# A change to a kernel

A Trainium2 kernel in Tile for eight cores. Each change is traced through the code before it is run; then its result is given, and at the end why.

## The inputs

From the reference program:

~~~python
D_MODEL = 1024
BATCH = 1
SEQ = 256
DEPTH = 2
GRID_W = 64
CTX_LEN = 256
D_FF = 2816
FFN_RES = 0.5
N_MOD = 9
RMS_EPS = 1e-6
NA_HEADS = 8
NA_HEAD_DIM = 64
NA_WIDTH = NA_HEADS * NA_HEAD_DIM
NA_KH = 8
NA_KW = 16
SC_WIDTH = D_MODEL // 2
AB_IN = 3 * NA_WIDTH + 3 * SC_WIDTH
AB_OUT = NA_WIDTH + SC_WIDTH
HY_WIDTH = D_MODEL
HY_EMB = 33
HY_BANDS = (HY_EMB - 1) // 2
HY_FFN = 64
HY_TARGET = 1e-2
HY_FAST_PCT = 0.3
HY_SLOW_PCT = 1.5
N_EVEN = (DEPTH + 1) // 2
N_ODD = DEPTH // 2
kernel_name = 'hybrid_na_shortconv_hyena_dit'
_drawn_inputs = setup_float32
def setup_float32(seed: int = 0) -> dict:
    key = jax.random.key(0)
    ks = jax.random.split(key, 26)
    f32 = jnp.float32
    nrm = lambda k, shape: jax.random.normal(k, shape, f32)
    lin = lambda k, shape, fan_in: nrm(k, shape) * fan_in ** -0.5
    return {
        'x': nrm(ks[0], (BATCH, SEQ, D_MODEL)),
        'c': nrm(ks[1], (BATCH, D_MODEL)),
        'ctx': nrm(ks[2], (BATCH, CTX_LEN, D_MODEL)),
        'c_ctx': nrm(ks[3], (D_MODEL,)),
        'w_mod': 0.5 * lin(ks[4], (DEPTH, D_MODEL, N_MOD * D_MODEL), D_MODEL),
        'b_mod': 0.02 * nrm(ks[5], (DEPTH, N_MOD * D_MODEL)),
        'norm_g': 1.0 + 0.05 * nrm(ks[6], (DEPTH, 6, D_MODEL)),
        'ffn_w_gate': lin(ks[7], (DEPTH, 2, D_MODEL, D_FF), D_MODEL),
        'ffn_w_up': lin(ks[8], (DEPTH, 2, D_MODEL, D_FF), D_MODEL),
        'ffn_w_down': lin(ks[9], (DEPTH, 2, D_FF, D_MODEL), D_FF),
        'ab_w_in': lin(ks[10], (N_EVEN, D_MODEL, AB_IN), D_MODEL),
        'na_rpb': 0.1 * nrm(ks[11], (N_EVEN, NA_HEADS, 2 * NA_KH - 1, 2 * NA_KW - 1)),
        'sc_conv_w': lin(ks[12], (N_EVEN, 3, SC_WIDTH), 3),
        'ab_w_out': lin(ks[13], (N_EVEN, AB_OUT, D_MODEL), AB_OUT),
        'hy_w_in': lin(ks[14], (N_ODD, D_MODEL, 3 * HY_WIDTH), D_MODEL),
        'hy_short_w': lin(ks[15], (N_ODD, 3, 3 * HY_WIDTH), 3),
        'hy_f_w1': lin(ks[16], (N_ODD, HY_EMB, HY_FFN), HY_EMB),
        'hy_f_b1': 0.02 * nrm(ks[17], (N_ODD, HY_FFN)),
        'hy_f_w2': lin(ks[18], (N_ODD, HY_FFN, HY_FFN), HY_FFN),
        'hy_f_b2': 0.02 * nrm(ks[19], (N_ODD, HY_FFN)),
        'hy_f_w3': lin(ks[20], (N_ODD, HY_FFN, HY_FFN), HY_FFN),
        'hy_f_b3': 0.02 * nrm(ks[21], (N_ODD, HY_FFN)),
        'hy_f_w4': lin(ks[22], (N_ODD, HY_FFN, 2 * HY_WIDTH), HY_FFN),
        'hy_sin_freq': 1.0 + 0.1 * nrm(ks[23], (N_ODD, HY_FFN)),
        'hy_bias': 0.5 * nrm(ks[24], (N_ODD, HY_WIDTH)),
        'hy_w_out': lin(ks[25], (N_ODD, HY_WIDTH, D_MODEL), HY_WIDTH),
    }
def setup_float32(seed=0):
    import zlib
    import numpy as np
    out = dict(_drawn_inputs(seed))
    spreads = {}
    factors = {'na_rpb': 31.813,
     'hy_f_b1': 5.879,
     'hy_f_b2': 5.167,
     'hy_f_b3': 6.319,
     'ctx': 8.0,
     'c_ctx': 5.461}
    for name, (base, spread) in spreads.items():
        noise = np.random.default_rng([zlib.crc32(name.encode()), seed]).standard_normal(out[name].shape)
        drawn = base * np.exp(spread * noise) if base else spread * noise
        out[name] = __import__('jax').numpy.asarray(drawn.astype(out[name].dtype))
    for name, factor in factors.items():
        out[name] = (out[name] * factor).astype(out[name].dtype)
    return out
def setup_inputs():
    return {k: jnp.asarray(v).astype(jnp.bfloat16) for k, v in setup_float32(0).items()}
~~~

## The kernel

This version passes the check below. Parts that the changes do not touch are left out, as marked.

~~~python
import math
import ml_dtypes
import numpy as np
import concourse.bass as bass
from concourse import mybir
BF = mybir.dt.bfloat16
F32 = mybir.dt.float32
ALU = mybir.AluOpType
AF = mybir.ActivationFunctionType
AX = mybir.AxisListType
GROUPS = [list(range(8))]
R8 = ("core_a", "core_b", "hbm")
D = 1024
EPS = 1e-6
# ... lines 15 to 28 left out
def _constants():
    p = np.arange(128)
    early = np.zeros((128, 256), np.float32)
    early[:, :128] = np.eye(128)
    early[:, 128:256] = 1.0 / D
    late = np.zeros((128, 128 + 128 + 2048), np.float32)
    qrev = (p // 64) * 64 + 63 - p % 64
    late[p, qrev] = 1.0
# ... lines 37 to 53 left out
    negt = -t.astype(np.float32).reshape(2, 128).T.copy()
    bf = lambda a: np.ascontiguousarray(a).astype(ml_dtypes.bfloat16)
    f = lambda a: np.ascontiguousarray(a).astype(np.float32)
    early = np.concatenate([bf(early).view(np.float32), np.pad(f(z), ((0, 95), (0, 0)))], axis=1)
    return early, bf(late), f(deltas), f(negt)
def kernel(tc, ins, outs):
    nc = tc.nc
    out = outs[0]
    V, S, T = nc.vector, nc.scalar, nc.tensor
    c_early, c_late, c_del, c_negt = [nc.inline_tensor(a, name=n) for n, a in zip(("k_early", "k_late", "k_del", "k_negt"), _constants())]
    pid = nc.partition_id()
    from contextlib import ExitStack
    es = ExitStack()
    with es:
        W = es.enter_context(tc.sbuf_pool(name="wts", bufs=1))
        P = es.enter_context(tc.sbuf_pool(name="work", bufs=2))
        PS = es.enter_context(tc.psum_pool(name="ps", bufs=2))
        def ps(tag, dt=F32):
            return PS.tile([128, 512] if dt == F32 else [128, 1024], dt, tag=tag, name="ps_" + tag, bufs=2 if tag in "my" else 1)
# ... lines 73 to 78 stand in the diff
            return nc.sync.dma_start(out=out, in_=in_)
        def bulk(out, in_):
            d = dma(out, in_)
            depth = 3 if len(big) < 12 else 2
# ... lines 83 to 88 stand in the diff
        cc_t = W.tile([128, 2], BF, name="cc_t")
        dma(out=cc_t[:, 0:1], in_=ins["c"].rearrange("o p -> p o"))
        dma(out=cc_t[:, 1:2], in_=ins["c_ctx"].rearrange("(p o) -> p o", o=1))
        wm = {}
        def load_mod(l, p0, p1, pieces=2):
            t = wm[l, p0] = P.tile([128, 3072], BF, name="wm", bufs=3)[:, 0 : (p1 - p0) * 1024]
            n = (p1 - p0) * 1024 // pieces
            for i in range(pieces):
                bulk(out=t[:, i * n : (i + 1) * n], in_=ins["w_mod"][l, :, p0 * 1024 + i * n : p0 * 1024 + (i + 1) * n])
        load_mod(0, 0, 2, 1)
        xt = [P.tile([128, 2, 1024], BF, tag="xt", name=n) for n in ("xt", "ct")]
        bulk(out=xt[0][:, 0], in_=ins["x"][0, 0:128])
        early32 = W.tile([128, 384], F32, name="early")
        dma(out=early32[:], in_=c_early[:, :])
        early = early32[:, 0:128].bitcast(BF)
        ident, ones = early[:, 0:128], early[:, 128:256]
        bmr = W.tile([72, 2, 128], BF, name="bmr")
        dma(out=bmr[:], in_=ins["b_mod"].rearrange("l (j p) -> j l p", p=128))
# ... lines 107 to 116 stand in the diff
            load_w(wu, "wu", "ffn_w_up", l, f)
        def load_d(l, f):
# ... lines 119 to 196 stand in the diff
        ST = ("A", "B")
        def bc(v, n):
            return v.unsqueeze(2).to_broadcast([128, v.shape[1], n])
        def exchange(kind, dst, src, pattern, stream):
            with tc.collective(replica_groups=GROUPS, shared_outs=[dst], sems=1, stream=stream) as cc:
                inc = cc.remote_dma_broadcast_einops(dst, src, remote_sem=cc.sems[0], **{kind: pattern})
                cc.wait_inc(cc.sems[0], inc, acquire=[dst])
# ... lines 204 to 207 left out
        mod = {}
        class ModGroup:
            def __init__(self, l, parts, ncol, stream):
                self.l, self.parts, self.ncol, self.stream = l, parts, ncol, stream
                self.lo, self.hi = parts[0][0], parts[-1][1]
                self.nb = (self.hi - self.lo) * 8
            def mm(self):
                l, nb, ncol = self.l, self.nb, self.ncol
                pm = ps("m")
                pmv = pm[:, 0 : nb * 2].rearrange("p (j c) -> p j c", c=2)
                for p0, p1 in self.parts:
# ... lines 219 to 227 stand in the diff
                V.tensor_reduce(out=tot[:].rearrange("p c j -> p (c j)"), in_=self.allp[:].rearrange("p r f -> p f r"), axis=AX.X, op=ALU.add)
                V.tensor_add(out=tot[:], in0=tot[:], in1=bmT[:, l, self.lo * 8 : self.hi * 8].unsqueeze(1).to_broadcast([128, ncol, nb]))
                for c in range(ncol):
                    for i in range(self.lo, self.hi):
                        mod[l, i, c] = tot[:, c, (i - self.lo) * 8 : (i - self.lo + 1) * 8]
        def vec_a(l, gi, i, c):
            t = W.tile([128, 8], F32, name=f"va{l}{i}{c}")
            V.scalar_tensor_tensor(out=t[:], in0=mod[l, i, c], scalar=1.0, in1=g_(l, gi), op0=ALU.add, op1=ALU.mult)
            return t
        def vec_w(l, gi, i, c, f):
            t = W.tile([128, 8], F32, name=f"vw{l}{i}{c}")
            V.scalar_tensor_tensor(out=t[:], in0=mod[l, i, c], scalar=f, in1=g_(l, gi), op0=ALU.mult, op1=ALU.mult)
            return t
        def rstd(k0, k1):
            S.activation(out=rr[:, k0:k1], in_=ssq[:, k0:k1], func=AF.Ln, bias=epst[:], scale=1.0 / D)
            S.activation(out=rr[:, k0:k1], in_=rr[:, k0:k1], func=AF.Exp, scale=-0.5)
# ... lines 244 to 247 left out
        def filter_prep():
            for nm, r in (("1", 33), ("2", 64), ("3", 64)):
                fwf[nm] = W.tile([r, 64], F32, name="fwf" + nm)
# ... lines 251 to 253 left out
        def filter_mm(i):
            nm = str(i + 1)
# ... lines 256 to 268 left out
        PIECES = ((128, 0, 256), (96, 256, 384))
        def down(pairs, stream):
            send = P.tile([128, 8, 8, 16], BF, name="send")
            for tag, b0, b1, eng in (("y", 0, 4, "act"), ("y", 4, 6, "dve"), ("u", 6, 8, "act")):
# ... lines 273 to 277 left out
                dst = send[:, :, b0:b1, :].rearrange("p s b t -> p b s t")
# ... lines 279 to 282 left out
            recv = P.tile([128, 8, 8, 16], BF, name="recv", bufs=3)
            exchange("rearrange", recv[:], send[:], "R p S b t -> S p R b t", stream)
            return recv
        class Ffn:
# ... lines 287 to 289 left out
            def G(self):
                self.g = [ps("g"), ps("h")]
                self.mm(self.g, wg[self.ly, self.f], (0, 1, 2))
                self.sg = P.tile([128, 384], F32, name="sg")
                self.a = P.tile([128, 384], BF, name="act")
            def mm(self, dst, w, chunks):
                for c in chunks:
                    o, m = CH[c]
                    for kb in range(8):
                        T.matmul(dst[c // 2][:m, c % 2 * 128 : c % 2 * 128 + 128], w[:, kb, o : o + m], self.hv(kb), start=(kb == 0), stop=(kb == 7))
            def U(self, chunks):
                if 0 in chunks:
                    self.u = [ps("u"), ps("v")]
                self.mm(self.u, wu[self.ly, self.f], chunks)
            def e(self, i):
                m, lo, hi = PIECES[i]
                gs = self.g[i][:m, 0 : hi - lo]
                if self.table == "silu":
# ... lines 308 to 315 stand in the diff
                S.activation(out=self.t[i], in_=self.t[i], func=AF.Exp, scale=-1.0)
            def sgm(self, i):
                m, lo, hi = PIECES[i]
                V.tensor_mul(out=self.sg[:m, lo:hi], in0=self.g[i][:m, 0 : hi - lo], in1=self.t[i])
            def act(self, i):
                m, lo, hi = PIECES[i]
                V.tensor_mul(out=self.a[:m, lo:hi], in0=self.u[i][:m, 0 : hi - lo], in1=self.sg[:m, lo:hi])
            def D(self):
                w = wd[self.ly, self.f]
                return down([(w[:m, c, :], self.a[:m, c * 128 : c * 128 + 128]) for c, (o, m) in enumerate(CH)], self.stream)
        class Chain:
            def __init__(self, recv, key, w, a, b, stream, last=False):
                self.recv, self.key, self.w, self.a, self.b, self.stream, self.last = recv, key, w, a, b, stream, last
            def R(self):
                yp = ps("m")
                yv = self.yv = yp[:, 0:128].rearrange("p (b t) -> p b t", b=8)
                for s in range(8):
                    T.matmul(yv, ident, self.recv[:, s], start=(s == 0), stop=(s == 7))
            def R2(self):
                self.sq = P.tile([128, 8, 16], BF, name="sq")
                S.activation(out=self.sq[:], in_=self.yv, func=AF.Square)
                self.yw = P.tile([128, 8, 16], F32, name="yw")
                V.tensor_mul(out=self.yw[:], in0=self.yv, in1=bc(self.w, 16))
# ... lines 339 to 346 left out
            def S1(self):
                self.r1 = self.sums(self.sq)
            def M(self):
                V.tensor_mul(out=self.yw[:], in0=self.yw[:], in1=self.r1)
            def N(self):
# ... lines 352 to 360 left out
            def A(self):
                self.xa = P.tile([128, 8, 16], F32, name="xa")
                V.tensor_mul(out=self.xa[:], in0=self.xn[:], in1=bc(self.a, 16))
            def Q(self):
                self.sq2 = P.tile([128, 8, 16], BF, name="sq2")
                S.activation(out=self.sq2[:], in_=self.xn[:], func=AF.Square)
            def S2(self):
                h = P.tile([128, 8, 16], BF, name="hsend")
                r2 = self.sums(self.sq2)
                V.tensor_mul(out=self.xa[:], in0=self.xa[:], in1=r2)
                V.tensor_add(out=h[:], in0=self.xa[:], in1=bc(self.b, 16))
                self.send(h)
            def send(self, h):
                self.hall = P.tile([128, 8, 8, 16], BF, tag="hall", name="hall", bufs=5)
# ... lines 375 to 387 stand in the diff
            F.l(1)
            F.sgm(0)
# ... lines 390 to 400 stand in the diff
                C.Q()
                C.A()
                C.S2()
            return F.D()
        def chain_all(C):
            C.R()
            C.R2()
            C.S1()
            C.M()
            C.N()
            if not C.last:
                C.Q()
                C.A()
                C.S2()
        fill(7)
        sc = W.tile([128, 2], BF, name="sc")
        ct_ = W.tile([128, 2], F32, name="ct_")
        S.activation(out=ct_[:], in_=cc_t[:], func=AF.Exp, scale=-1.0)
        V.tensor_scalar_min(out=ct_[:], in0=ct_[:], scalar1=3.0e38)
        S.activation(out=ct_[:], in_=ct_[:], func=AF.Ln, bias=1.0)
# ... lines 421 to 427 stand in the diff
        rr = W.tile([128, 4], F32, name="rr")
        def stat(k, eng):
            junk = P.tile([128, 1024], BF, tag="k2", name="junk", bufs=4)
            src = xt[k // 2][:, k % 2, :]
            if eng == "act":
                S.activation(out=junk[:], in_=src, func=AF.Square, accum_out=ssq[:, k : k + 1])
            else:
                V.scalar_tensor_tensor(out=junk[:], in0=src, scalar=1.0, in1=src, op0=ALU.mult, op1=ALU.mult, accum_out=ssq[:, k : k + 1])
# ... lines 436 to 442 left out
        def scale_x(k):
            xn = xns[k] = P.tile([128, 1024], BF, tag="k2", name="xn", bufs=4)
            V.tensor_scalar(out=xn[:], in0=xt[k // 2][:, k % 2, :], scalar1=rr[:, k : k + 1], scalar2=None, op0=ALU.mult)
# ... lines 446 to 453 left out
        def modulate(k):
            ht = h0[k] = P.tile([128, 8, 128], BF, tag="hall", name=f"h0{k}", bufs=5)
            c = k // 2
            for i, (lo, hi) in enumerate(XB):
                for b in range(lo, hi):
                    src, sv, bv = xT[k][i][:, (b - lo) * 128 : (b - lo) * 128 + 128], a1[c][:, b : b + 1], b1[c][:, b : b + 1]
# ... lines 460 to 467 left out
        V.tensor_copy(out=bmT[:], in_=pt[:, 0:144].rearrange("p (l j) -> p l j", l=2))
        V.tensor_copy(out=ngT[:], in_=pt[:, 144:240])
        fill(2)
        m0.reduce()
        a1 = [vec_a(0, 0, 1, c) for c in range(2)]
        b1 = [mod[0, 0, c] for c in range(2)]
        modulate(0)
        stat(1, "dve")
# ... lines 476 to 519 stand in the diff
        rest = W.tile([128, 4, 8, 16], F32, name="rest")
        V.tensor_copy(out=rest[:], in_=pt[:, 0:512].rearrange("p (b k q) -> p k b q", b=8, k=4))
# ... lines 522 to 675 stand in the diff
                if i == 0:
# ... lines 677 to 686 stand in the diff
        w4f = W.tile([64, 256], F32, name="w4f")
        V.tensor_copy(out=w4f[:], in_=w4[:].rearrange("p d c -> p (d c)"))
        fA = W.tile([128, 2, 128], BF, name="fA")
        fB = W.tile([128, 2, 128], BF, name="fB")
        ffs = {}
        def filt_mm(jb):
            pf = ps("m")
            T.matmul(pf[:, 0:256], hd[:, jb * 128 : jb * 128 + 128], w4f[:], start=True, stop=True)
# ... lines 695 to 705 left out
        def filt_dft():
            pk = ps("m")
            pkv = pk[:].rearrange("p (q c) -> p q c", q=4)
            for q in range(4):
                src = fA if q < 2 else fB
# ... lines 711 to 717 left out
        hdg = W.tile([128, 9, 128], BF, name="hdg")
        def hy_short():
            psw = ps("m", BF)
            T.transpose(psw[:, 0:9], hsr[:], ident[:9, :9])
            V.tensor_copy(out=hsw[:], in_=psw[:, 0:9])
            for k in range(9):
                V.tensor_scalar(out=hdg[:, k, :], in0=ident, scalar1=hsw[:, k : k + 1], scalar2=None, op0=ALU.mult)
# ... lines 725 to 748 stand in the diff
        w4v = vec_w(1, 1, 2, 0, 0.5)
        a5 = vec_a(1, 2, 4, 0)
        b5 = mod[1, 3, 0]
        w5 = vec_w(1, 3, 5, 0, 1.0)
        a6 = vec_a(1, 4, 7, 0)
# ... lines 754 to 806 stand in the diff
        V.tensor_mul(out=uu[:], in0=cv[2][:, 0:256], in1=x1s[:])
        x0s = W.tile([128, 256], F32, name="x0s")
        S.activation(out=x0s[:], in_=cv[0][:, 0:256], func=AF.Copy)
        pt = ps("m", BF)
        for h in range(2):
# ... lines 812 to 818 stand in the diff
                T.matmul(puv[:, q, :], fwdc[:, h, q * 128 : q * 128 + 128], uT[:, h, :], start=(h == 0), stop=(h == 1))
        PA = W.tile([128, 4, 128], BF, name="PA")
        PB = W.tile([128, 4, 128], BF, name="PB")
        V.tensor_mul(out=PA[:], in0=puv, in1=KA[:])
        V.tensor_mul(out=PB[:], in0=puv, in1=KB[:])
        zz = W.tile([128, 256], BF, name="zz")
        recv = {}
        for h in range(2):
            sl = slice(h * 128, h * 128 + 128)
# ... lines 828 to 836 left out
        r0 = run(f[0])
        c0 = Chain(r0, (0, 0), w6[:], None, None, "A", last=True)
        r1 = run(f[1], c0)
        c1 = Chain(r1, (0, 1), w6[:], None, None, "B", last=True)
# ... lines 841 to 858 left out
~~~

## The check

Each version is built for the chip and then run in the instruction-level simulator with its race detector on. The run must end, and the outputs must be finite and agree with the reference within bounds. A version can fail by a data race, a semaphore race, a deadlock, NaN or inf, wrong values, a read of memory that it has not written, or a refusal by the build. The simulator fills memory that was never written with NaN and refuses most reads of bytes that still belong to an earlier tile. Tile gives a tile its slot at its first write; tiles of one tag take their slots in the order in which the code first writes them, while other ready work may be reordered; a deadlock over slots is found when the kernel is built. The race detector takes semaphore waits and drains, with what follows from them, as order. Queue order serves between TensorE's matmuls and transposes, except in the row-tile case below; on another engine it does not order a compute instruction's write after an earlier compute instruction's read, whatever the distance. It also counts as data races, when nothing orders them, two engines on one PSUM bank and 32-partition quadrant, reads included; two matmuls from different row tiles of one tiling mode into one bank and quadrant; and two Pool instructions in which different Q7 cores both read or both write the same 16 partitions, the cores being counted from each operand's start partition. A wait on an engine's compute instruction covers its earlier compute instructions. Most reads of SBUF or PSUM bytes last written under another tensor's name are refused, padding included.

## Change 1, to the kernel above

~~~diff
--- before.py
+++ after.py
@@ -73,6 +73,7 @@
         NOSYNC = mybir.DependencyInfo(mybir.DependencyClass.NoSync, mybir.DependencyReason.DATA)
         SYNC = mybir.DependencyInfo(mybir.DependencyClass.Sync, mybir.DependencyReason.DATA)
         big = []
+        gates = []
         def after(inst, dep, info=NOSYNC):
             tc.add_manual_dep(inst.ins, dep.ins.name, info, reason="order")
         def dma(out, in_):
@@ -83,6 +84,8 @@
             if len(big) >= depth:
                 after(d, big[-depth], SYNC)
             big.append(d)
+            if gates:
+                after(d, gates.pop(), SYNC)
         sched = tc.manual_schedule(engines={mybir.EngineType.PE, mybir.EngineType.Activation, mybir.EngineType.DVE, mybir.EngineType.SP, mybir.EngineType.Pool})
         es.enter_context(sched)
         pre_le = S.preload_act_table_set("natural_log_exp_and_others")
@@ -107,10 +110,12 @@
         ngr = W.tile([96, 128], BF, name="ngr")
         dma(out=ngr[:], in_=ins["norm_g"].rearrange("l i (b p) -> (l i b) p", p=128))
         wg, wu, wd = {}, {}, {}
-        def load_w(store, nm, key, l, f):
-            t = store[l, f] = W.tile([128, 8, 352], BF, name=f"{nm}{l}{f}")
+        def load_w(store, nm, key, l, f, pieces=(0, 1)):
+            if 0 in pieces:
+                store[l, f] = W.tile([128, 8, 352], BF, name=f"{nm}{l}{f}")
+            t = store[l, f]
             src = ins[key][l, f].rearrange("(k p) n -> p k n", p=128)
-            for i in range(2):
+            for i in pieces:
                 bulk(out=t[:, 4 * i : 4 * i + 4], in_=src[:, 4 * i : 4 * i + 4])
         def load_gu(l, f):
             load_w(wg, "wg", "ffn_w_gate", l, f)
@@ -119,78 +124,13 @@
             t = wd[l, f] = W.tile([128, 3, 1024], BF, name=f"wd{l}{f}")
             bulk(out=t[:, 0:2, :], in_=ins["ffn_w_down"][l, f, 0:256].rearrange("(k p) n -> p k n", p=128))
             bulk(out=t[0:96, 2, :], in_=ins["ffn_w_down"][l, f, 256:352])
-        load_w(wg, "wg", "ffn_w_gate", 0, 0)
-        bulk(out=xt[0][:, 1], in_=ins["x"][0, 128:256])
-        fw = {}
-        for nm, r in (("1", 33), ("2", 64), ("3", 64)):
-            fw[nm] = W.tile([r, 64], BF, name="fw" + nm)
-        load_w(wu, "wu", "ffn_w_up", 0, 0)
-        fb = W.tile([64, 4], BF, name="fb")
-        load_d(0, 0)
-        def load_filter():
-            for i, nm in enumerate(("hy_sin_freq", "hy_f_b1", "hy_f_b2", "hy_f_b3")):
-                nc.gpsimd.dma_start(out=fb[:, (i + 3) % 4 : (i + 3) % 4 + 1], in_=ins[nm].rearrange("o p -> p o"))
-            for nm in ("1", "2", "3"):
-                nc.gpsimd.dma_start(out=fw[nm][:], in_=ins["hy_f_w" + nm][0])
-        for h in range(2):
-            bulk(out=xt[1][:, h], in_=ins["ctx"][0, h * 128 : h * 128 + 128])
-        load_mod(0, 2, 5)
-        own = P.tile([64, 1024], BF, name="own", bufs=1)
-        for i, nm in enumerate(("x", "ctx")):
-            for h in range(2):
-                dma(out=own[(i * 2 + h) * 16 : (i * 2 + h) * 16 + 16, :], in_=ins[nm][0, bass.ds(pid * 16 + h * 128, 16), :])
-        wab = W.tile([128, 8, 6, 64], BF, name="wab")
-        for slot, piece in enumerate((0, 4, 1, 5, 2, 3)):
-            bulk(out=wab[:, :, slot, :], in_=ins["ab_w_in"][0, :, bass.ds(pid * 64 + piece * 512, 64)].rearrange("(k p) n -> p k n", p=128))
-        late = W.tile([128, 2304], BF, name="late")
-        bulk(out=late[:], in_=c_late[:, :])
-        perm, m01, mneg = late[:, 0:128], late[:, 128:192], late[:, 192:256]
-        fwdc = late[:, 256:1280].rearrange("p (s f) -> p s f", s=2)
-        invc = late[:, 1280:2304].rearrange("p (q t) -> p q t", q=4)
-        raw = W.tile([128, 2, 4, 64], BF, name="raw")
-        rpb = ins["na_rpb"]
-        for qr in range(4):
-            src = bass.AP(rpb.tensor if hasattr(rpb, "tensor") else rpb, (7 - qr) * 31 + 15 - 63, [[1, 64], [31, 4], [1, 64]])
-            dma(out=raw[(qr % 2) * 64 : (qr % 2) * 64 + 64, qr // 2, :, :], in_=src)
-        scw = W.tile([128, 3], BF, name="scw")
-        dma(out=scw[64:128, :], in_=ins["sc_conv_w"][0].rearrange("k p -> p k"))
-        wo = W.tile([128, 1024], BF, name="wo")
-        bulk(out=wo[0:64, :], in_=ins["ab_w_out"][0, bass.ds(pid * 64, 64), :])
-        bulk(out=wo[64:128, :], in_=ins["ab_w_out"][0, bass.ds(pid * 64 + 512, 64), :])
-        load_mod(0, 5, 7)
-        load_mod(0, 7, 9)
-        load_gu(0, 1)
-        load_d(0, 1)
-        load_mod(1, 0, 3)
-        load_gu(1, 0)
-        load_d(1, 0)
-        load_mod(1, 3, 6)
-        load_mod(1, 6, 9)
-        w4 = W.tile([64, 2, 128], BF, name="w4")
-        for d in range(2):
-            dma(out=w4[:, d, :], in_=ins["hy_f_w4"][0, :, bass.ds(pid * 128 + d * 1024, 128)])
-        hsr = W.tile([9, 128], BF, name="hsr")
-        for k in range(3):
-            dma(out=hsr[k * 3 : k * 3 + 3, :], in_=ins["hy_short_w"][0, k].rearrange("(s c) -> s c", s=3)[:, bass.ds(pid * 128, 128)])
-        hyb = W.tile([1, 128], BF, name="hyb")
-        dma(out=hyb[:], in_=ins["hy_bias"][:, :])
-        delr = W.tile([128, 128], F32, name="delr")
-        dma(out=delr[:], in_=c_del[0, bass.ds(pid * 128, 128)].partition_broadcast(128))
-        negt = W.tile([128, 2], F32, name="negt")
-        dma(out=negt[:], in_=c_negt[:, :])
-        why = W.tile([128, 8, 3, 128], BF, name="why")
-        for s in range(3):
-            bulk(out=why[:, :, s, :], in_=ins["hy_w_in"][0, :, bass.ds(pid * 128 + s * 1024, 128)].rearrange("(k p) n -> p k n", p=128))
-        who = W.tile([128, 1024], BF, name="who")
-        bulk(out=who[:], in_=ins["hy_w_out"][0])
-        load_gu(1, 1)
-        load_d(1, 1)
+        load_w(wg, "wg", "ffn_w_gate", 0, 0, (0,))
         epst = W.tile([128, 1], F32, name="epst")
         V.memset(epst[:], EPS)
         warm = W.tile([128, 512], BF, name="warm")
         V.memset(warm[:], 0.0)
-        def fill(n, cols=512):
-            p = ps("y")
+        def fill(n, cols=512, tag="y"):
+            p = ps(tag)
             for i in range(n):
                 T.matmul(p[:, 0:cols], warm[:, 0:128], warm[:, 0:cols], start=True, stop=True)
         I32 = mybir.dt.int32
@@ -219,9 +159,10 @@
                     for j in range((p1 - p0) * 8):
                         T.matmul(pmv[:, (p0 - self.lo) * 8 + j, :], wm[l, p0][:, j * 128 : j * 128 + 128], sc[:], start=True, stop=True)
                 part = P.tile([128, ncol, nb], F32, tag="part", name=f"part{l}{self.lo}")
-                V.tensor_copy(out=part[:], in_=pmv[:, :, 0:ncol].rearrange("p j c -> p c j"))
+                copied = V.tensor_copy(out=part[:], in_=pmv[:, :, 0:ncol].rearrange("p j c -> p c j"))
                 self.allp = P.tile([128, 8, ncol * nb], F32, tag="allp", name=f"allp{l}{self.lo}")
                 exchange("repeat", self.allp[:], part[:].rearrange("p c j -> p (c j)"), "R p f -> S p R f", self.stream)
+                return copied
             def reduce(self):
                 l, nb, ncol = self.l, self.nb, self.ncol
                 tot = W.tile([128, ncol, nb], F32, name=f"tot{l}{self.lo}")
@@ -308,8 +249,9 @@
                     S.activation(out=self.sg[:m, lo:hi], in_=gs, func=AF.Silu)
                     return
                 t = self.t[i] = P.tile([128, 256], F32, name="silt")[:m, 0 : hi - lo]
-                S.activation(out=t, in_=gs, func=AF.Exp, scale=-1.0)
+                i = S.activation(out=t, in_=gs, func=AF.Exp, scale=-1.0)
                 V.tensor_scalar_min(out=t, in0=t, scalar1=3.0e38)
+                return i
             def l(self, i):
                 S.activation(out=self.t[i], in_=self.t[i], func=AF.Ln, bias=1.0)
             def x(self, i):
@@ -375,13 +317,18 @@
                 exchange("repeat", self.hall[:], h[:], "R p b t -> S p R b t", self.stream)
             def hv(self, kb):
                 return self.hall[:, :, kb, :]
-        def run(F, C=None):
+        def run(F, C=None, before=None, loads=None):
             F.G()
-            F.e(0)
+            first = F.e(0)
+            if loads:
+                gates.append(first)
+                loads()
             F.e(1)
             F.l(0)
             if C:
                 C.R()
+                if before:
+                    before()
                 C.R2()
             F.x(0)
             F.U((0,))
@@ -390,11 +337,10 @@
             if C:
                 C.S1()
                 C.M()
+                C.N()
             F.x(1)
             F.U((1, 2))
             F.act(0)
-            if C:
-                C.N()
             F.sgm(1)
             F.act(1)
             if C and not C.last:
@@ -421,7 +367,60 @@
         S.activation(out=ct_[:], in_=ct_[:], func=AF.Exp, scale=-1.0)
         V.tensor_mul(out=sc[:], in0=ct_[:], in1=cc_t[:])
         m0 = ModGroup(0, [(0, 2)], 2, "A")
-        m0.mm()
+        gates.append(m0.mm())
+        load_w(wg, "wg", "ffn_w_gate", 0, 0, (1,))
+        bulk(out=xt[0][:, 1], in_=ins["x"][0, 128:256])
+        fw = {}
+        for nm, r in (("1", 33), ("2", 64), ("3", 64)):
+            fw[nm] = W.tile([r, 64], BF, name="fw" + nm)
+        load_w(wu, "wu", "ffn_w_up", 0, 0)
+        fb = W.tile([64, 4], BF, name="fb")
+        load_d(0, 0)
+        def load_filter():
+            for i, nm in enumerate(("hy_sin_freq", "hy_f_b1", "hy_f_b2", "hy_f_b3")):
+                nc.gpsimd.dma_start(out=fb[:, (i + 3) % 4 : (i + 3) % 4 + 1], in_=ins[nm].rearrange("o p -> p o"))
+            for nm in ("1", "2", "3"):
+                nc.gpsimd.dma_start(out=fw[nm][:], in_=ins["hy_f_w" + nm][0])
+        for h in range(2):
+            bulk(out=xt[1][:, h], in_=ins["ctx"][0, h * 128 : h * 128 + 128])
+        load_mod(0, 2, 5)
+        own = P.tile([64, 1024], BF, name="own", bufs=1)
+        for i, nm in enumerate(("x", "ctx")):
+            for h in range(2):
+                dma(out=own[(i * 2 + h) * 16 : (i * 2 + h) * 16 + 16, :], in_=ins[nm][0, bass.ds(pid * 16 + h * 128, 16), :])
+        wab = W.tile([128, 8, 6, 64], BF, name="wab")
+        for slot, piece in enumerate((0, 4, 1, 5, 2, 3)):
+            bulk(out=wab[:, :, slot, :], in_=ins["ab_w_in"][0, :, bass.ds(pid * 64 + piece * 512, 64)].rearrange("(k p) n -> p k n", p=128))
+        late = W.tile([128, 2304], BF, name="late")
+        bulk(out=late[:], in_=c_late[:, :])
+        perm, m01, mneg = late[:, 0:128], late[:, 128:192], late[:, 192:256]
+        fwdc = late[:, 256:1280].rearrange("p (s f) -> p s f", s=2)
+        invc = late[:, 1280:2304].rearrange("p (q t) -> p q t", q=4)
+        raw = W.tile([128, 2, 4, 64], BF, name="raw")
+        rpb = ins["na_rpb"]
+        for qr in range(4):
+            src = bass.AP(rpb.tensor if hasattr(rpb, "tensor") else rpb, (7 - qr) * 31 + 15 - 63, [[1, 64], [31, 4], [1, 64]])
+            dma(out=raw[(qr % 2) * 64 : (qr % 2) * 64 + 64, qr // 2, :, :], in_=src)
+        scw = W.tile([128, 3], BF, name="scw")
+        dma(out=scw[64:128, :], in_=ins["sc_conv_w"][0].rearrange("k p -> p k"))
+        wo = W.tile([128, 1024], BF, name="wo")
+        bulk(out=wo[0:64, :], in_=ins["ab_w_out"][0, bass.ds(pid * 64, 64), :])
+        bulk(out=wo[64:128, :], in_=ins["ab_w_out"][0, bass.ds(pid * 64 + 512, 64), :])
+        load_mod(0, 5, 7)
+        load_mod(0, 7, 9)
+        w4 = W.tile([64, 2, 128], BF, name="w4")
+        for d in range(2):
+            dma(out=w4[:, d, :], in_=ins["hy_f_w4"][0, :, bass.ds(pid * 128 + d * 1024, 128)])
+        hsr = W.tile([9, 128], BF, name="hsr")
+        for k in range(3):
+            dma(out=hsr[k * 3 : k * 3 + 3, :], in_=ins["hy_short_w"][0, k].rearrange("(s c) -> s c", s=3)[:, bass.ds(pid * 128, 128)])
+        hyb = W.tile([1, 128], BF, name="hyb")
+        dma(out=hyb[:], in_=ins["hy_bias"][:, :])
+        delr = W.tile([128, 128], F32, name="delr")
+        dma(out=delr[:], in_=c_del[0, bass.ds(pid * 128, 128)].partition_broadcast(128))
+        negt = W.tile([128, 2], F32, name="negt")
+        dma(out=negt[:], in_=c_negt[:, :])
+        load_gu(0, 1)
         load_filter()
         fill(4)
         ssq = W.tile([128, 4], F32, name="ssq")
@@ -476,44 +475,63 @@
         rstd(1, 2)
         S.preload_act_table_set("silu_and_others")
         scale_x(1)
+        def newton(sl):
+            Q = nc.gpsimd
+            v = W.tile([128, 2], F32, name="nv")
+            it = W.tile([128, 2], I32, name="ni")
+            yi = W.tile([128, 2], I32, name="ny")
+            Q.tensor_scalar(out=v[:], in0=ssq[:, sl], scalar1=1.0 / D, scalar2=EPS, op0=ALU.mult, op1=ALU.add)
+            V.tensor_single_scalar(out=it[:], in_=v[:].bitcast(I32), scalar=1, op=ALU.logical_shift_right)
+            V.tensor_scalar(out=yi[:], in0=it[:], scalar1=-1.0, scalar2=float(0x5F3759DF), op0=ALU.mult, op1=ALU.add)
+            y = yi[:].bitcast(F32)
+            for n in range(3):
+                t1 = W.tile([128, 2], F32, name=f"nt{n}")
+                Q.tensor_mul(out=t1[:], in0=y, in1=y)
+                Q.tensor_mul(out=t1[:], in0=t1[:], in1=v[:])
+                Q.tensor_scalar(out=t1[:], in0=t1[:], scalar1=-0.5, scalar2=1.5, op0=ALU.mult, op1=ALU.add)
+                dst = rr[:, sl] if n == 2 else W.tile([128, 2], F32, name=f"nz{n}")[:]
+                Q.tensor_mul(out=dst, in0=t1[:], in1=y)
+                y = dst
         fx = [Ffn(h0v(k), 0, 0, ST[k % 2], "silu" if k < 2 else None) for k in range(4)]
         res = {}
         recv = {}
         fx[0].G()
+        fx[0].U((0, 1, 2))
         transposes(1, "yy")
         fx[0].e(0)
         fx[0].e(1)
         modulate(1)
-        fx[0].U((0, 1, 2))
-        fx[0].act(0)
-        fx[0].act(1)
         filter_prep()
         filter_mm(0)
         filter_arg(0)
+        fx[0].act(0)
+        fx[0].act(1)
         filter_sin(0)
         fx[1].G()
         fx[1].e(0)
         fx[1].e(1)
         filter_mm(1)
+        recv[0] = fx[0].D()
+        stat(2, "act")
         filter_arg(1)
         filter_sin(1)
-        recv[0] = fx[0].D()
+        stat(3, "act")
         filter_mm(2)
+        fx[1].U((0, 1, 2))
+        newton(slice(2, 4))
         filter_arg(2)
         filter_sin(2)
         hd = filt["hd"]
         S.preload_act_table_set("natural_log_exp_and_others")
-        fx[1].U((0, 1, 2))
         fx[1].act(0)
         fx[1].act(1)
-        stat(2, "dve")
         recv[1] = fx[1].D()
-        rstd(2, 3)
+        m1 = ModGroup(0, [(2, 5)], 2, "B")
+        m1.mm()
         scale_x(2)
         transposes(2, "uv")
         modulate(2)
-        stat(3, "act")
-        rstd(3, 4)
+        scale_x(3)
         pt = ps("m", BF)
         for b in range(8):
             T.transpose(pt[:, b * 64 : b * 64 + 64], own[:, b * 128 : b * 128 + 128], ident[:64, :64])
@@ -522,154 +540,169 @@
         for i in range(2):
             for h in range(2):
                 res[i, h] = rest[:, i * 2 + h]
-        scale_x(3)
-        F = fx[2]
-        F.G()
-        F.e(0)
-        F.e(1)
-        F.l(0)
-        F.x(0)
-        F.sgm(0)
-        F.l(1)
-        F.x(1)
-        m1 = ModGroup(0, [(2, 5)], 2, "B")
-        m1.mm()
-        F.U((0, 1, 2))
-        F.sgm(1)
-        F.act(0)
-        F.act(1)
+        chx, chc = [], []
+        def vectors1():
+            m1.reduce()
+            chx[0].w, chx[0].a, chx[0].b = vec_w(0, 1, 2, 0, 0.5)[:], vec_a(0, 2, 4, 0)[:], mod[0, 3, 0]
+        chx = [Chain(recv[h], (0, h), None, None, None, ST[h]) for h in range(2)]
+        recv[2] = run(fx[2], chx[0], before=vectors1)
+        chc = [Chain(recv[2], (1, 0), None, None, None, "A")]
         transposes(3, "yy")
         modulate(3)
-        recv[2] = F.D()
-        m1.reduce()
-        w1 = [vec_w(0, 1, 2, c, 0.5) for c in range(2)]
-        a2 = [vec_a(0, 2, 4, c) for c in range(2)]
-        b2 = [mod[0, 3, c] for c in range(2)]
-        chx = [Chain(recv[h], (0, h), w1[0][:], a2[0][:], b2[0], ST[h]) for h in range(2)]
-        chc = [Chain(recv[2], (1, 0), w1[1][:], a2[1][:], b2[1], "A")]
-        recv[3] = run(fx[3], chx[0])
-        chc.append(Chain(recv[3], (1, 1), w1[1][:], a2[1][:], b2[1], "B"))
         qT = W.tile([64, 256], BF, name="qT")
         kT = W.tile([64, 512], BF, name="kT")
         vv = W.tile([128, 4, 64], BF, name="vv")
         gb = W.tile([128, 256], BF, name="gb")
         gx = W.tile([128, 258], BF, name="gx")
         gct = W.tile([128, 256], F32, name="gct")
-        V.memset(gx[64:128, 0:1], 0.0)
-        V.memset(gx[64:128, 257:258], 0.0)
         bm = W.tile([128, 2, 4, 64], BF, name="bm")
+        dg = W.tile([128, 3, 64], BF, name="dg")
+        scf = W.tile([128, 3], F32, name="scf")
         m01b = m01.unsqueeze(1).to_broadcast([128, 8, 64])
         mnegb = mneg.unsqueeze(1).to_broadcast([128, 8, 64])
         rawv = raw[:].rearrange("p h r c -> p (h r) c")
         bmv = bm[:].rearrange("p h r c -> p (h r) c")
-        V.tensor_mul(out=bmv, in0=rawv, in1=m01b)
-        V.tensor_add(out=bmv, in0=bmv, in1=mnegb)
-        dg = W.tile([128, 3, 64], BF, name="dg")
-        scf = W.tile([128, 3], F32, name="scf")
-        V.tensor_copy(out=scf[64:128, :], in_=scw[64:128, :])
+        Q = nc.gpsimd
+        Q.memset(gx[64:128, 0:1], 0.0)
+        Q.memset(gx[64:128, 257:258], 0.0)
+        Q.tensor_copy(out=scf[64:128, :], in_=scw[64:128, :])
         for k in range(3):
-            V.tensor_scalar(out=dg[64:128, k, :], in0=early[64:128, 64:128], scalar1=scf[64:128, k : k + 1], scalar2=None, op0=ALU.mult)
+            Q.tensor_scalar(out=dg[64:128, k, :], in0=early[64:128, 64:128], scalar1=scf[64:128, k : k + 1], scalar2=None, op0=ALU.mult)
+        Q.tensor_mul(out=bmv, in0=rawv, in1=m01b)
+        Q.tensor_add(out=bmv, in0=bmv, in1=mnegb)
+        chx[1].w, chx[1].a, chx[1].b = chx[0].w, chx[0].a, chx[0].b
+        w1c = vec_w(0, 1, 2, 1, 0.5)
+        a2c = vec_a(0, 2, 4, 1)
+        chc[0].w, chc[0].a, chc[0].b = w1c[:], a2c[:], mod[0, 3, 1]
+        recv[3] = run(fx[3], chx[1])
+        chc.append(Chain(recv[3], (1, 1), w1c[:], a2c[:], mod[0, 3, 1], "B"))
         def v_finish(src, blk):
             vt = P.tile([64, 128], BF, name="vt")
             V.tensor_copy(out=vt[:], in_=src)
             pv = ps("m", BF)
             T.transpose(pv[:, 0:64], vt[:], ident[:64, :64])
             V.tensor_copy(out=vv[:, blk, :], in_=pv[:, 0:64])
-        def inproj(h):
-            hv = chx[h].hv
-            p1, p2, p3 = ps("g"), ps("u"), ps("y")
-            for pp, lo in ((p1, 0), (p2, 2), (p3, 4)):
-                for kb in range(8):
-                    T.matmul(pp[:, 0:128], wab[:, kb, lo : lo + 2, :].rearrange("p a n -> p (a n)"), hv(kb), start=(kb == 0), stop=(kb == 7))
-            return p1, p2, p3
-        def inproj_evac(h, p1, p2, p3):
+        IP = {}
+        def inproj(h, i):
+            p = IP[h, i] = ps("guh"[i])
+            for kb in range(8):
+                T.matmul(p[:, 0:128], wab[:, kb, 2 * i : 2 * i + 2, :].rearrange("p a n -> p (a n)"), chx[h].hv(kb), start=(kb == 0), stop=(kb == 7))
+        def ev1(h):
             sl = slice(h * 128, h * 128 + 128)
-            S.activation(out=gct[64:128, sl], in_=p1[64:128, 0:128], func=AF.Copy)
-            S.activation(out=qT[:, sl], in_=p1[0:64, 0:128], func=AF.Copy, scale=0.125)
-            V.tensor_copy(out=kT[:, sl], in_=p2[0:64, 0:128])
-            V.tensor_mul(out=gx[64:128, 1 + h * 128 : 129 + h * 128], in0=p2[64:128, 0:128], in1=gct[64:128, sl])
-            S.activation(out=gb[64:128, sl], in_=p3[64:128, 0:128], func=AF.Copy)
-            v_finish(p3[0:64, 0:128], h)
+            S.activation(out=gct[64:128, sl], in_=IP[h, 0][64:128, 0:128], func=AF.Copy)
+            S.activation(out=qT[:, sl], in_=IP[h, 0][0:64, 0:128], func=AF.Copy, scale=0.125)
+        def ev2(h):
+            sl = slice(h * 128, h * 128 + 128)
+            V.tensor_mul(out=gx[64:128, 1 + h * 128 : 129 + h * 128], in0=IP[h, 1][64:128, 0:128], in1=gct[64:128, sl])
+            V.tensor_copy(out=kT[:, sl], in_=IP[h, 1][0:64, 0:128])
+        def ev3(h):
+            sl = slice(h * 128, h * 128 + 128)
+            S.activation(out=gb[64:128, sl], in_=IP[h, 2][64:128, 0:128], func=AF.Copy)
+            v_finish(IP[h, 2][0:64, 0:128], h)
         m2 = ModGroup(0, [(5, 7), (7, 9)], 1, "A")
-        C, C2 = chx[1], chc[0]
+        C, C2 = chc
         C.R()
         C.R2()
-        C2.R()
-        C2.R2()
+        m2.mm()
         C.S1()
         C.M()
         C.N()
+        fill(2)
+        C.Q()
+        C.A()
+        C.S2()
+        inproj(0, 0)
+        ev1(0)
+        inproj(0, 1)
+        ev2(0)
+        inproj(0, 2)
+        C2.R()
+        C2.R2()
+        ev3(0)
+        inproj(1, 0)
         C2.S1()
         C2.M()
         C2.N()
-        C.Q()
+        inproj(1, 1)
         C2.Q()
-        C.A()
-        C.S2()
         C2.A()
+        ev1(1)
         C2.S2()
-        pA = inproj(0)
-        inproj_evac(0, *pA)
-        m2.mm()
-        C = chc[1]
-        C.R()
-        C.R2()
-        C.S1()
-        C.M()
-        C.N()
-        C.Q()
-        C.A()
-        C.S2()
-        pB = inproj(1)
-        inproj_evac(1, *pB)
+        ev2(1)
+        inproj(1, 2)
+        ev3(1)
         m2.reduce()
         w2 = vec_w(0, 3, 5, 0, 1.0)
         a3 = vec_a(0, 4, 7, 0)
         b3 = mod[0, 6, 0]
         w3 = vec_w(0, 5, 8, 0, 0.5)
         cat = W.tile([128, 256], BF, name="cat")
-        for h in range(2):
+        def shortconv(h):
             pc = ps("m")
             for k in range(3):
                 T.matmul(pc[64:128, 0:128], dg[64:128, k, :], gx[64:128, h * 128 + k : h * 128 + k + 128], start=(k == 0), stop=(k == 2))
             V.tensor_mul(out=cat[64:128, h * 128 : h * 128 + 128], in0=pc[64:128, 0:128], in1=gb[64:128, h * 128 : h * 128 + 128])
         scp = []
-        for h in range(2):
+        def scores_lat(h):
             p = ps("y")
             sl = slice(h * 128, h * 128 + 128)
             T.matmul(p[:, 0:256], perm, bm[:, h].rearrange("p r c -> p (r c)"), start=True, stop=False)
             T.matmul(p[:, 0:256], qT[:, sl], kT[:, 0:256], start=False, stop=True)
             scp.append(p)
+        def scores_ctx(h, j):
+            T.matmul(scp[h][:, 256 + j * 128 : 384 + j * 128], qT[:, h * 128 : h * 128 + 128], kT[:, 256 + j * 128 : 384 + j * 128], start=True, stop=True)
+        def kv(j, slot, tag):
+            p = ps(tag)
+            for kb in range(8):
+                T.matmul(p[0:64, 0:128], wab[:, kb, slot, :], chc[j].hv(kb), start=(kb == 0), stop=(kb == 7))
+            return p
+        def k_evac(j, p):
+            return S.activation(out=kT[:, 256 + j * 128 : 384 + j * 128], in_=p[0:64, 0:128], func=AF.Copy)
+        scores_lat(0)
+        pk = kv(0, 2, "g")
+        k_evac(0, pk)
+        pv_ = kv(0, 4, "u")
+        scores_lat(1)
+        v_finish(pv_[0:64, 0:128], 2)
+        scores_ctx(0, 0)
+        scores_ctx(1, 0)
+        nms = []
         for h in range(2):
-            hv = chc[h].hv
-            pk = ps("g")
-            for kb in range(8):
-                T.matmul(pk[0:64, 0:128], wab[:, kb, 2, :], hv(kb), start=(kb == 0), stop=(kb == 7))
-            S.activation(out=kT[:, 256 + h * 128 : 384 + h * 128], in_=pk[0:64, 0:128], func=AF.Copy)
-            pv_ = ps("u")
-            for kb in range(8):
-                T.matmul(pv_[0:64, 0:128], wab[:, kb, 4, :], hv(kb), start=(kb == 0), stop=(kb == 7))
-            v_finish(pv_[0:64, 0:128], 2 + h)
+            shortconv(h)
+            nma = P.tile([128, 1], F32, name="nma")
+            V.tensor_reduce(out=nma[:], in_=scp[h][:, 0:384], axis=AX.X, op=ALU.max, negate=True)
+            nms.append(nma)
+        fill(3, 256, "v")
+        pk = kv(1, 2, "g")
+        gates.append(k_evac(1, pk))
+        load_d(0, 1)
+        load_mod(1, 0, 3)
+        load_mod(1, 3, 6)
+        load_mod(1, 6, 9)
+        load_gu(1, 0)
+        load_d(1, 0)
+        pv_ = kv(1, 4, "u")
         prs = []
         for h in range(2):
-            sc_ps = scp[h]
-            sl = slice(h * 128, h * 128 + 128)
-            T.matmul(sc_ps[:, 256:512], qT[:, sl], kT[:, 256:512], start=True, stop=True)
+            scores_ctx(h, 1)
             nm = P.tile([128, 1], F32, name="nm")
-            V.tensor_reduce(out=nm[:], in_=sc_ps[:], axis=AX.X, op=ALU.max, negate=True)
+            V.tensor_reduce(out=nm[:], in_=scp[h][:, 384:512], axis=AX.X, op=ALU.max, negate=True)
+            V.tensor_tensor(out=nm[:], in0=nm[:], in1=nms[h][:], op=ALU.min)
             pr = P.tile([128, 512], BF, name="pr")
             sm = P.tile([128, 1], F32, name="sm")
-            S.activation(out=pr[:], in_=sc_ps[:], func=AF.Exp, bias=nm[:], accum_out=sm[:])
+            S.activation(out=pr[:], in_=scp[h][:], func=AF.Exp, bias=nm[:], accum_out=sm[:])
             prs.append((pr, sm))
+        v_finish(pv_[0:64, 0:128], 3)
+        fill(2, 512, "v")
         recv = {}
+        pTss = []
         for h in range(2):
             pr, sm = prs[h]
-            sl = slice(h * 128, h * 128 + 128)
             V.reciprocal(out=sm[:], in_=sm[:])
             di = P.tile([128, 128], BF, name="di")
             V.tensor_scalar(out=di[:], in0=ident, scalar1=sm[:], scalar2=None, op0=ALU.mult)
             pTs = P.tile([128, 512], BF, name="pTs")
-            for i, tag in enumerate(("g", "u")):
+            for i, tag in enumerate(("gu", "hv")[h]):
                 pT = ps(tag)
                 for kb in range(2):
                     T.matmul(pT[:, kb * 128 : kb * 128 + 128], pr[:, (2 * i + kb) * 128 : (2 * i + kb) * 128 + 128], di[:], start=True, stop=True)
@@ -677,10 +710,15 @@
                     S.activation(out=pTs[:, 0:256], in_=pT[:, 0:256], func=AF.Copy)
                 else:
                     V.tensor_copy(out=pTs[:, 256:512], in_=pT[:, 0:256])
+            pTss.append(pTs)
+        for h in range(2):
+            sl = slice(h * 128, h * 128 + 128)
             po = ps("m")
             for kb in range(4):
-                T.matmul(po[0:64, 0:128], vv[:, kb, :], pTs[:, kb * 128 : kb * 128 + 128], start=(kb == 0), stop=(kb == 3))
+                T.matmul(po[0:64, 0:128], vv[:, kb, :], pTss[h][:, kb * 128 : kb * 128 + 128], start=(kb == 0), stop=(kb == 3))
             V.tensor_copy(out=cat[0:64, sl], in_=po[0:64, 0:128])
+            if h == 0:
+                fill(1, 512, "v")
             recv[h] = down([(wo[:], cat[:, sl])], ST[h])
         m3 = ModGroup(1, [(0, 3), (3, 6), (6, 9)], 1, "A")
         ch = [Chain(recv[h], (0, h), w2[:], a3[:], b3, ST[h]) for h in range(2)]
@@ -725,24 +763,42 @@
         def second_pair(c0, c1):
             c0.R()
             c0.R2()
+            fill(1, 256)
             c0.S1()
             c0.M()
             c0.N()
+            fill(2)
             c0.Q()
             c0.A()
             c1.R()
             c1.R2()
             c0.S2()
+            fill(1, 256)
             c1.S1()
             c1.M()
             c1.N()
+            fill(2)
             c1.Q()
             c1.A()
             c1.S2()
+            fill(2)
+        filt_mm(0)
+        fill(3)
+        filt_mm(1)
         second_pair(*ch)
         m3.mm()
+        hy_short()
+        filt_dft()
         f = [Ffn(ch[h].hv, 0, 1, ST[h]) for h in range(2)]
-        r0 = run(f[0])
+        why = W.tile([128, 8, 3, 128], BF, name="why")
+        who = W.tile([128, 1024], BF, name="who")
+        def load_hy():
+            for s_ in range(3):
+                bulk(out=why[:, :, s_, :], in_=ins["hy_w_in"][0, :, bass.ds(pid * 128 + s_ * 1024, 128)].rearrange("(k p) n -> p k n", p=128))
+        def load_hy2():
+            bulk(out=who[:], in_=ins["hy_w_out"][0])
+            load_w(wg, "wg", "ffn_w_gate", 1, 1)
+        r0 = run(f[0], loads=load_hy)
         m3.reduce()
         a4 = vec_a(1, 0, 1, 0)
         b4 = mod[1, 0, 0]
@@ -754,53 +810,47 @@
         b6 = mod[1, 6, 0]
         w6 = vec_w(1, 5, 8, 0, 0.5)
         c0 = Chain(r0, (0, 0), w3[:], a4[:], b4, "A")
-        r1 = run(f[1], c0)
+        r1 = run(f[1], c0, loads=load_hy2)
         c1 = Chain(r1, (0, 1), w3[:], a4[:], b4, "B")
-        filt_mm(0)
         f = [Ffn(c.hv, 1, 0, s) for c, s in ((c0, "A"), (c1, "B"))]
-        r0 = run(f[0], c1)
+        r0 = run(f[0], c1, loads=lambda: load_w(wu, "wu", "ffn_w_up", 1, 1))
         c0 = Chain(r0, (0, 0), w4v[:], a5[:], b5, "A")
-        filt_mm(1)
-        r1 = run(f[1], c0)
+        r1 = run(f[1], c0, loads=lambda: load_d(1, 1))
         c1 = Chain(r1, (0, 1), w4v[:], a5[:], b5, "B")
-        hy_short()
-        filt_dft()
         pp = W.tile([128, 3, 258], BF, name="pp")
         V.memset(pp[:, :, 0:1], 0.0)
         V.memset(pp[:, :, 257:258], 0.0)
-        def hy_in(h, c):
-            out = []
-            for s, tag in enumerate(("g", "u", "y")):
-                pi = ps(tag)
-                for kb in range(8):
-                    T.matmul(pi[:, 0:128], why[:, kb, s, :], c.hv(kb), start=(kb == 0), stop=(kb == 7))
-                out.append(pi)
-            return out
-        def hy_evac(h, ps3):
-            for s, pi in enumerate(ps3):
-                dst = pp[:, s, 1 + h * 128 : 129 + h * 128]
-                if s == 1:
-                    V.tensor_copy(out=dst, in_=pi[:, 0:128])
-                else:
-                    S.activation(out=dst, in_=pi[:, 0:128], func=AF.Copy)
+        def hy_in(h, c, s):
+            pi = ps("guh"[s])
+            for kb in range(8):
+                T.matmul(pi[:, 0:128], why[:, kb, s, :], c.hv(kb), start=(kb == 0), stop=(kb == 7))
+            dst = pp[:, s, 1 + h * 128 : 129 + h * 128]
+            if s == 1:
+                V.tensor_copy(out=dst, in_=pi[:, 0:128])
+            else:
+                S.activation(out=dst, in_=pi[:, 0:128], func=AF.Copy)
+        for s_ in (1, 2, 0):
+            hy_in(0, c0, s_)
+        fill(3)
         c1.R()
         c1.R2()
+        fill(1)
         c1.S1()
         c1.M()
         c1.N()
+        fill(2)
         c1.Q()
         c1.A()
-        p0 = hy_in(0, c0)
         c1.S2()
-        hy_evac(0, p0)
-        p1 = hy_in(1, c1)
-        hy_evac(1, p1)
+        fill(5)
+        for s_ in (1, 2, 0):
+            hy_in(1, c1, s_)
         cv = {}
-        for s, tag in ((1, "u"), (2, "y"), (0, "g")):
+        for s_, tag in ((1, "u"), (2, "v"), (0, "g")):
             pc = ps(tag)
             for k in range(3):
-                T.matmul(pc[:, 0:256], hdg[:, k * 3 + s, :], pp[:, s, k : k + 256], start=(k == 0), stop=(k == 2))
-            cv[s] = pc
+                T.matmul(pc[:, 0:256], hdg[:, k * 3 + s_, :], pp[:, s_, k : k + 256], start=(k == 0), stop=(k == 2))
+            cv[s_] = pc
         x1s = W.tile([128, 256], F32, name="x1s")
         S.activation(out=x1s[:], in_=cv[1][:, 0:256], func=AF.Copy)
         uu = W.tile([128, 256], BF, name="uu")
@@ -812,7 +862,7 @@
             T.transpose(pt[:, h * 128 : h * 128 + 128], uu[:, h * 128 : h * 128 + 128], ident)
         uT = W.tile([128, 2, 128], BF, name="uT")
         V.tensor_copy(out=uT[:], in_=pt[:, 0:256].rearrange("p (h c) -> p h c", h=2))
-        pu = ps("g")
+        pu = ps("h")
         puv = pu[:].rearrange("p (q c) -> p q c", q=4)
         for q in range(4):
             for h in range(2):
~~~

### Trace

1. Hunks in order.
- `gates` and `bulk`: a SYNC edge from one stored instruction to the next bulk DMA.
- `load_w` takes `pieces`; most loads move behind `m0.mm()`; `fill` takes a tag.
- `ModGroup.mm`, `Ffn.e` return an instruction; `run` gains `before` and `loads`, and moves `C.N()` earlier.
- `newton`: Pool and DVE arithmetic on `ssq`, `rr`, tiles `nv`, `ni`, `ny`, `nt*`, `nz*`.
- FFN start reordered over PSUM tags g, h, u, v, y, m.
- Setup of `gx`, `scf`, `dg`, `bm` moves from DVE to Pool.
- In-projection, context keys and values, scores and softmax split up; tags g, u, h, v, y, m.
- Layer-1 loads, filter work, `hy_in`, `cv` and `pu` move or change tag.

2. Gates: can SP wait for something behind it? `gates.append(m0.mm())` stores the DVE copy of `pm`. That copy needs `wm[0,0]`, loaded by `load_mod(0, 0, 2, 1)` before the gate, and `sc`, from `cc_t`, also loaded before. The first bulk after it is `wg` piece 1. In `run`, `first = F.e(0)` is the Exp on ACT, since `loads` is passed only to Ffn objects without "silu"; it needs `wg` of that layer, loaded earlier. `k_evac` returns its activation. Every append is followed by at least one `bulk`, which pops it. Each edge points backwards in code, so no cycle comes from here.

3. Loads against first reads. `wg[0,0]`: piece 0 creates the tile, piece 1 fetches it from `store`. `wd[0,1]` and the layer-1 `wm` tiles are issued at the attention block, ahead of `f[0].D()` and `m3.mm()`. `why` is filled inside the first `run(f[0], loads=load_hy)`; `who` and `wg[1,1]` in the next run, `wu[1,1]` and `wd[1,1]` in the two after. All come before `hy_in` and the last Ffn pair. For `wm` with three slots: (0,7,9) reuses (0,0,2) after `m0.mm`; (1,0,3) reuses (0,2,5) after `m1.mm`; (1,3,6) and (1,6,9) reuse the `m2` pieces after `m2.mm`. Each release precedes its load in code.

4. `newton(slice(2, 4))`: `ssq` columns 2 and 3 come from the two `stat(.., "act")` calls ahead of it. The magic subtraction goes through fp32, so the seed is rounded in its low bits; three Newton steps absorb that. `yi[:].bitcast(F32)` keeps the tensor's name. Operands are SBUF, so Pool may read them. `rr[:, 2:4]` is written at n = 2, before `scale_x(2)`. Values hold.

5. Slots in tag `k2` (four): junk0, xn0, junk1, xn1, then junk2, junk3, xn2, xn3. xn3 takes xn1's slot, free once `transposes(1, "yy")` is done, which stands earlier. `hall` (five): h00, h01, h02, chx0, h03, chx1, chc0, chc1; chx1 takes h00's slot after fx[0], chc0 h01's, chc1 h02's. The next chain takes h03's, last read by fx[3]; the one after takes chx0's, last read in `inproj(0, 2)`. `recv` (three): recv[3] takes recv[0]'s, read by `chx[0].R` in the run before. No slot cycle.

6. PSUM tags of one bank. `inproj(1, 0)` reuses g after `ev1(0)`; `inproj(1, 1)` reuses u after `ev2(0)`; `inproj(1, 2)` reuses h after `ev3(0)`. `kv(0, 2, "g")` follows `ev1(1)`, `kv(0, 4, "u")` follows `ev2(1)`. The y pair holds `scp[0]` and `scp[1]` until the Exp; the fills between go to "v", so no third y tile is asked for while both live. For h = 1, pT takes h and v, both drained. In `scores_ctx` `start=True` clears has-written bits of the bank but, as the Trainium skill's PSUM page says, not the data; the finished columns 0 to 255 stay. `nma` covers 0:384, `nm` 384:512, and the minimum of two negated maxima is the negated overall maximum. The tags close.

7. Does the Pool setup block order its own cores? The lines are `Q.memset(gx[64:128, 0:1], 0.0)`, its twin, `Q.tensor_copy(out=scf[64:128, :], ...)`, three `Q.tensor_scalar(out=dg[64:128, k, :], in0=early[64:128, 64:128], scalar1=scf[...])`, then `Q.tensor_mul(out=bmv, in0=rawv, in1=m01b)` and `Q.tensor_add`. The check counts cores from each operand's start partition. For `dg[64:128]` core 0 writes partitions 64–79, core 1 80–95, core 2 96–111, core 3 112–127; it reads `early` the same way. For `bmv`, which starts at 0, core 4 writes partitions 64–79, core 5 80–95, and so on, and core 4 reads `raw` there. So different cores write, and read, the same 16-partition blocks in neighbouring instructions.

8. Is there a wait between them? The k = 0 `tensor_scalar` depends on `scf`, so a wait there covers the copy and the memsets. `tensor_mul` reads `raw` and `late`, both DMA-written, and writes the fresh `bm`. It shares no tile with `dg`, `scf` or `early`; its dependencies name DMAs only. The later `tensor_add` waits on `tensor_mul`, too late. Queue order does not help: the Trainium skill's GPSIMD page says consecutive Pool instructions are no barrier between Q7 cores and that a core starts the next one when its own share ends. The k = 0, 1, 2 `dg` writes stay unordered against the `bm` write. In the earlier version all of these ran on DVE, where the rule did not arise.

9. Does different bytes excuse it? `dg` and `bm` are separate tiles, so no byte conflicts. But the rule as worded names the 16 partitions, and includes two reads, which byte overlap alone would never make a hazard. It therefore reads as a partition-level rule, and the pair meets it. The same form appears between `newton`'s last write of `rr` (start 0) and the first memset (start 64), though collective instructions on Pool, not printed in full, may order those.

10. Remaining places. `filt_mm` before `second_pair` needs `hd`, `w4f`, `delr`, `negt`, all earlier. `cv[2]` in v and `pu` in h follow drained tiles. The inner lines of `sums`, `N` and `filter_mm` are left out and are not guessed at. `vectors1` sets `chx[0].w` before `R2` reads it.

11. Weighing: slots, gates, values and first reads close. One fault stands: the Pool `dg` writes starting at partition 64 and the Pool `bm` product starting at 0, with no semaphore between. It follows from operands and fixed issue order, so it is expected on every schedule. The doubt left is whether the detector wants a byte overlap. The forecast is a data race on Pool.

Verdict before the run: it fails with a data race (chance of passing: 35 in 100).

### Result

The version passed the check.

## Why change 1 passed

A near version deadlocked:

~~~text
concourse.bass_interp.DeadlockException: Deadlock detected!
Tile ps_y_1277 (needed by I-1278, InstMatmult from kernel.py::135) is waiting for a slot of tag 'y' of pool 'ps' (bufs=2); all of that tag's slots are held by ps_y_1231, ps_y_1253.
If the tiles on a line above must be live at the same time, raise bufs= for their tag or give some of them another tag.
Core 0, ins I-1279, InstMatmult from kernel.py::135 deadlocked waiting for instruction I-1278, InstMatmult from kernel.py::135 to start in instruction I-1279
Core 0, ins I-1280, InstMatmult from kernel.py::135 deadlocked waiting for instruction I-1279, InstMatmult from kernel.py::135 to start in instruction I-1280
[cut]
~~~

From that version to this one:

~~~diff
--- before.py
+++ after.py
@@ -130,6 +130,6 @@
         warm = W.tile([128, 512], BF, name="warm")
         V.memset(warm[:], 0.0)
-        def fill(n, cols=512):
-            p = ps("y")
+        def fill(n, cols=512, tag="y"):
+            p = ps(tag)
             for i in range(n):
                 T.matmul(p[:, 0:cols], warm[:, 0:128], warm[:, 0:cols], start=True, stop=True)
@@ -673,5 +673,5 @@
             V.tensor_reduce(out=nma[:], in_=scp[h][:, 0:384], axis=AX.X, op=ALU.max, negate=True)
             nms.append(nma)
-        fill(3, 256)
+        fill(3, 256, "v")
         pk = kv(1, 2, "g")
         gates.append(k_evac(1, pk))
@@ -694,5 +694,5 @@
             prs.append((pr, sm))
         v_finish(pv_[0:64, 0:128], 3)
-        fill(2)
+        fill(2, 512, "v")
         recv = {}
         pTss = []
@@ -719,5 +719,5 @@
             V.tensor_copy(out=cat[0:64, sl], in_=po[0:64, 0:128])
             if h == 0:
-                fill(1)
+                fill(1, 512, "v")
             recv[h] = down([(wo[:], cat[:, sl])], ST[h])
         m3 = ModGroup(1, [(0, 3), (3, 6), (6, 9)], 1, "A")
~~~

The easiest place to break is PSUM tag `y`, which has two slots by `bufs=2 if tag in "my" else 1`. `scores_lat` takes one for each half, `scp[0]` and `scp[1]`. Both stay live until `S.activation(out=pr[:], in_=scp[h][:], func=AF.Exp, ...)`, which needs `scores_ctx(h, 1)`.

In the near version `fill(3, 256)` sat between and asked for a third `y` tile. The message shows an `InstMatmult` waiting for tag `y` with both slots held by `ps_y_1231` and `ps_y_1253`. The repair's first hunk puts line 135 on the `T.matmul` of `fill`, and the three instructions named there, I-1278 to I-1280, match `fill(3, 256)`. The holders are the last two `y` tiles written before it, which are the score tiles. PE appears in `tc.manual_schedule`, so the remaining score matmuls stand behind that fill. They feed the Exps that free the slots: a cycle.

`fill(3, 256, "v")` with `p = ps(tag)` breaks it. Tag `v` last held `self.u[1]` of `fx[3]`, whose reader `F.act(1)` stands earlier. The two later fills come after both Exps in code, so they likely never closed the cycle; their move alone is not run.

The forecast Pool pair writes and reads different tiles: `dg`, `scf` and `early` against `bm`, `raw` and `late`. No bytes are shared, but the check's rule names partitions, not bytes. As the version passed under that rule, the pair was likely ordered; the wait itself is not printed.

The trace in hindsight. Step 8 likely went wrong where it says that the `dg` writes "stay unordered against the `bm` write". Step 9's partition-level reading follows the check's words, which name 16 partitions and count two reads as well. The GPSIMD page's hazard is a Pool read of partitions that another core wrote in the preceding instruction, giving stale bytes. The printed operands show none: `tensor_mul` reads `raw` and `late`, both loaded by DMA, and `tensor_add` reads `bm` with the same start as its writer.

Step 8 inferred the lack of a wait from shared tiles alone; the emitted waits are not printed, so which one orders the pair is not shown. Step 11's "expected on every schedule" rested on that and fell with it.

Step 6 did visit the place the near version broke, and closed it with the right reason, "no third y tile is asked for while both live". The core-numbering hazard itself stands on trn2.

To carry over. When filler matmuls are added between the first write and last read of PSUM tiles, count the live tiles of the filler's tag against its `bufs`. Before calling two Pool instructions with different start partitions a race, look for a wait between them in what was built; the absence of a shared tile in the code does not show that there is none.
